# A change to a kernel

A Trainium2 kernel in raw Bass. Each change is traced through the code before it is run; then its result is given, and at the end why.

## The inputs

From the reference program:

~~~python
D_MODEL = 1024
BATCH = 1
SEQ = 256
DEPTH = 2
CHUNK = 64
EXPAND = 2
D_INNER = EXPAND * D_MODEL
POOL_WINDOWS = (2, 4, 8, 16)
N_POOL_GROUPS = len(POOL_WINDOWS)
POOL_GROUP = D_INNER // N_POOL_GROUPS
HGRN_HEAD_DIM = 128
HGRN_HEADS = D_INNER // HGRN_HEAD_DIM
N_MIXERS = 2
N_POOL_LAYERS = (DEPTH + 1) // 2
N_HGRN_LAYERS = DEPTH // 2
EPS = 1e-6
DEPTH_2 = 1
GRID_W = 64
CTX_LEN = 256
HEAD_DIM = 64
ATT_W = D_MODEL // 2
NA_HEADS = ATT_W // HEAD_DIM
NA_ROWS_MAX = 8
NA_COLS = 16
NA_QCOLS = 16
SG_W = D_MODEL // 4
SG_GROUPS = 4
SG_CHUNK = 128
CV_W = D_MODEL // 4
CV_GROUPS = 4
CV_KERNEL = 31
MIX_W = ATT_W + SG_W + CV_W
N_IN = 3 * ATT_W + 2 * SG_W + 2 * CV_W
D_FF = 256 * ((8 * D_MODEL // 3 + 255) // 256)
FFN_KERNEL = 3
NEG_INF = -1e30
_drawn_inputs = setup_inputs
def setup_inputs(seed=0):
    out = dict(first_inputs(seed))
    for name, value in second_inputs(seed + 1).items():
        if name != "x":
            out[name + "_2"] = value
    return out
def setup_inputs(seed=0):
    import zlib
    import numpy as np
    out = dict(_drawn_inputs(seed))
    spreads = {}
    factors = {'norm1_g_2': 5.311,
     'na_rpb_2': 8.0,
     'sg_norm_g_2': 8.0,
     'sg_norm_b_2': 24.314,
     'sg_b_2': 4.881,
     'cv_b_2': 64.0,
     'cv_norm_g_2': 57.764,
     'cv_norm_b_2': 180.524,
     'norm2_g_2': 3.556,
     'ffn_conv_b_2': 23.274}
    for name, (base, spread) in spreads.items():
        noise = np.random.default_rng([zlib.crc32(name.encode()), seed]).standard_normal(out[name].shape)
        drawn = base * np.exp(spread * noise) if base else spread * noise
        out[name] = __import__('jax').numpy.asarray(drawn.astype(out[name].dtype))
    for name, factor in factors.items():
        out[name] = (out[name] * factor).astype(out[name].dtype)
    return out
~~~

## The kernel

This version passes the check below. Parts that the changes do not touch are left out, as marked.

~~~python
from contextlib import ExitStack
import concourse.bass as bass
from concourse import mybir
P = 128
TOK = 256
D = 1024
KD = D // P
INNER = 2048
KI = INNER // P
HEADS = KI
ATT = 512
NA_HEADS = 8
DFF = 2816
KF = DFF // P
GRID = 64
TAPS = 31
UNIT = 2048
RING = 4
RAWS = 5
PAIRS = HEADS // 2
# ... lines 21 to 35 left out
    def up(self, instruction, *key, by=1):
        instruction.then_inc(self.h, by)
        self.n += by
        if key:
            self.table[(self.name,) + key] = self.n
        return self.n
# ... lines 42 to 66 left out
class Kernel:
# ... lines 68 to 84 left out
    def memory(self):
# ... lines 86 to 91 left out
        self.x_tok = new("x_tok", [2, D])
        x_at = self.top
        self.X2 = new("X2", [2, KD, TOK], F32R)
        self.XH, self.XL = self.X2[:, 0], self.X2[:, 1]
        self.ident = new("ident", [P])
        self.ones = new("ones", [P])
# ... lines 98 to 107 left out
        self.nstat = new("nstat", [2, 8])
# ... lines 109 to 122 left out
        self.XN1 = at(46, "XN1", [2, D])
        self.g_row = at(54, "g_row", [D])
# ... lines 125 to 175 left out
        self.h_shift = at(60, "h_shift", [D])
        self.h_gain = at(64, "h_gain", [D])
        self.e_row = at(68, "e_row", [D])
        self.XN3 = at(16, "XN3", [2, D])
        self.last_row = at(24, "last_row", [D])
        self.GP = [at(28 + 2.25 * j, f"GP{j}", [2, TOK + 2]) for j in range(2)]
        self.GC = [at(33 + 2 * j, f"GC{j}", [2, TOK]) for j in range(2)]
        self.FH = [at(37 + 2 * j, f"FH{j}", [2, TOK], F32R) for j in range(2)]
        self.FL = [at(41 + 2 * j, f"FL{j}", [2, TOK], F32R) for j in range(2)]
        self.UU = [at(56 + 2 * j, f"UU{j}", [2, TOK]) for j in range(2)]
        self.Y = at(46, "Y", [2, D])
# ... lines 187 to 189 left out
        bank = self.stack.enter_context
        self.acc = [bank(nc.psum_tensor(f"acc{b}", [P, 512], F32)) for b in range(4)]
        self.misc = [bank(nc.psum_tensor(f"misc{b}", [P, 512], F32)) for b in range(4)]
# ... lines 193 to 198 left out
        self.unit_over = signal("unit_over")
        self.tile_done = signal("tile_done")
        self.acc_free = [signal(f"acc_free{b}") for b in range(4)]
        self.V = signal("vector_step")
        self.A = signal("scalar_step")
        self.G = signal("pool_step")
        self.T = signal("tensor_step")
# ... lines 206 to 220 left out
    def slabs(self):
# ... lines 222 to 293 left out
        self.u_up, self.u_down = [], []
        for i in range(12):
# ... lines 296 to 298 left out
            if i:
                self.u_down.append(slab(0, Unit([w_down[:, 2 * i - 2:2 * i, :]], 2 * i - 2, 0)))
        self.split = -1
    def first(self, u, n=0):
        return self.slab[u][n]
    def load(self, v):
# ... lines 305 to 307 left out
        dst, c = self.raw[j][:, 0:s.width].rearrange("p (k n) -> p k n", k=s.k), 0
        for part in s.parts:
            wide = part.shape[2]
            self.raw_in[j].up(sp.dma_start(dst[:, :, c:c + wide], part), v, by=16)
            c += wide
    def load_piece(self, i):
        s, k = self.unit[0], slice(2 * i, 2 * i + 2)
        dst = self.raw[0][:, 0:s.width].rearrange("p (k n) -> p k n", k=s.k)
        self.piece_in[i].up(self.nc.sync.dma_start(dst[:, k, :], s.parts[0][:, k, :]), 0, by=16)
    def over(self, signal, v):
        self.table[("over", v)] = (signal.name, signal.n)
    def wait_over(self, eng, v):
        name, n = self.table.get(("over", v), ("tile_done", 1))
        eng.wait_ge((self.tile_done if name == "tile_done" else self.unit_over).h, n)
    def hi_piece(self, i):
        act, c = self.nc.scalar, slice(i * UNIT // 2, i * UNIT // 2 + UNIT // 2)
        act.wait_ge(self.piece_in[i].h, self.piece_in[i][0])
        self.hi_done.up(act.activation(self.w_hi[0][:, c], self.raw[0][:, c], ACT.Copy), "piece", i)
    def lo_piece(self, i):
        dve, c = self.nc.vector, slice(i * UNIT // 2, i * UNIT // 2 + UNIT // 2)
# ... lines 328 to 330 left out
    def hi(self, v):
        if v >= len(self.unit):
            return
        act, j, w = self.nc.scalar, v % RAWS, self.unit[v].width
        act.wait_ge(self.raw_in[j].h, self.raw_in[j][v])
        if v >= RING:
            self.wait_over(act, v - RING)
        self.hi_done.up(act.activation(self.w_hi[v % RING][:, 0:w], self.raw[j][:, 0:w], ACT.Copy), v)
# ... lines 339 to 345 left out
    def unit_ready(self, v):
        if v > self.split:
            self.nc.tensor.wait_ge(self.lo_done.h, self.lo_done[v])
            self.split = v
    def weights(self, v):
        s = self.unit[v]
        return [w[:, 0:s.width].rearrange("p (k n) -> p k n", k=s.k)
                for w in (self.w_hi[v % RING], self.w_lo[v % RAWS])]
    def project(self, u, n, col, X, K, ready=None):
        pe, (xh, xl) = self.nc.tensor, X
        t, b, use = self.tiles_of[u][n]
        v = next(v for v in self.slab[u] if self.unit[v].c0 <= col < self.unit[v].c0 + self.unit[v].n)
        (wh, wl), c = self.weights(v), col - self.unit[v].c0
        self.unit_ready(v)
        if use:
            pe.wait_ge(self.acc_free[b].h, use)
        o = self.acc[b][:, 0:TOK]
        for k in range(K):
            if ready:
                ready(k)
            pe.matmul(o, wh[:, k, c:c + P], xh[:, k, :], start=k == 0, stop=False)
            pe.matmul(o, wh[:, k, c:c + P], xl[:, k, :], start=False, stop=False)
            m = pe.matmul(o, wl[:, k, c:c + P], xh[:, k, :], start=False, stop=k == K - 1)
        assert self.tile_done.up(m) == t
        self.over(self.tile_done, v)
    def project_wide(self, u, n, col, ready=None):
        pe, (t, b, use) = self.nc.tensor, self.tiles_of[u][n]
        v = next(v for v in self.slab[u] if self.unit[v].c0 <= col < self.unit[v].c0 + self.unit[v].n)
        (wh, wl), c = self.weights(v), col - self.unit[v].c0
        self.unit_ready(v)
        if use:
            pe.wait_ge(self.acc_free[b].h, use)
        o, low = self.acc[b][:, :].rearrange("p (a t) -> p a t", a=2), self.acc[b][:, 0:TOK]
        for k in range(KD):
# ... lines 380 to 382 left out
            if k < KD - 1:
                pe.matmul(o, wh[:, k, c:c + P], both, start=k == 0, stop=False)
                pe.matmul(low, wl[:, k, c:c + P], self.XH[:, k, :], start=False, stop=False)
            else:
                pe.matmul(low, wl[:, k, c:c + P], self.XH[:, k, :], start=False, stop=False)
                m = pe.matmul(o, wh[:, k, c:c + P], both, start=False, stop=True)
        assert self.tile_done.up(m) == t
        self.over(self.tile_done, v)
    def project_tokens(self, u, tiles, units, col, width, X, ready=None, between=None, K=None):
        pe, (xh, xl) = self.nc.tensor, X
        K = K or sum(self.unit[v].k for v in units)
        for v in units:
            s, (wh, wl) = self.unit[v], self.weights(v)
            first, last = s.k0 == 0, s.k0 + s.k == K
            if v:
                self.unit_ready(v)
            for n in tiles:
# ... lines 400 to 402 left out
                o, ts, c = self.acc[b][:, 0:width], slice(half * P, half * P + P), col - s.c0
                for k in range(s.k):
# ... lines 405 to 408 left out
                    x, y = xh[:, s.k0 + k, ts], xl[:, s.k0 + k, ts]
                    end = last and k == s.k - 1
                    pe.matmul(o, x, wh[:, k, c:c + width], start=first and k == 0, stop=False)
                    pe.matmul(o, x, wl[:, k, c:c + width], start=False, stop=False)
                    m = pe.matmul(o, y, wh[:, k, c:c + width], start=False, stop=end)
                if last:
                    assert self.tile_done.up(m) == t
                    self.over(self.tile_done, v)
            if not last:
                self.unit_over.up(m)
                self.over(self.unit_over, v)
# ... lines 420 to 428 left out
        _, b, use = self.tiles_of[u][n]
# ... lines 430 to 447 left out
    def act_square(self, name, half, src, junk, c=None):
        self.A.up(self.nc.scalar.activation(junk, src, ACT.Square, bias=0.0,
                                            accum_out=self.nstat[:, half, (c or 0):(c or 0) + 1]),
                  "square", name, half, c or 0)
    def dve_part(self, name, half):
        dve = self.nc.vector
        dve.wait_ge(self.A.h, self.A["square", name, half, 0])
        self.V.up(dve.tensor_scalar(self.nstat[:, half, 2:3], self.nstat[:, half, 0:1], 1.0 / D, EPS, ALU.mult,
                                    ALU.add), "part", name, half)
    def act_root(self, name, half, parts=1):
# ... lines 458 to 461 left out
        bias = self.nstat[:, half, 2:3] if parts == 2 else self.eps[:, 0:1]
        self.A.up(act.activation(self.nstat[:, half, 3:4], self.nstat[:, half, parts - 1:parts], ACT.Sqrt, bias=bias,
                                 scale=1.0 / D), "root", name, half)
    def dve_root(self, name, half):
        dve = self.nc.vector
        dve.wait_ge(self.A.h, self.A["root", name, half])
        n = self.V.up(dve.reciprocal(self.nstat[:, half, 4:5], self.nstat[:, half, 3:4]), "rstd", name, half)
        dve.wait_ge(self.V.h, n)
    def dve_scale(self, name, half, src, dst, gain, shift=None, parts=2):
        dve, wide = self.nc.vector, D // parts
        for c in range(parts):
            f = slice(c * wide, c * wide + wide)
            if gain is None and half == 0:
# ... lines 475 to 486 stand in the diff
        return self.misc[self.BANKS_OF.get(name, self.BANKS)[2 * half + c]]
    def pe_turn(self, name, half, c, src):
        pe, n = self.nc.tensor, 2 * half + c
        pe.wait_ge(self.V.h, self.V["scaled", name, half, c])
        if n == 3 and name != "ctx":
            pe.wait_ge(self.V.h, self.V["xl", name, 0, 0])
        for k in range(4):
            m = pe.transpose(self.turn_bank_of(name, half, c)[:, k * P:k * P + P],
                             src[:, half, (4 * c + k) * P:(4 * c + k + 1) * P], self.ident[:, :])
        self.T.up(m, "turned", name, half, c)
# ... lines 497 to 500 left out
    def act_high(self, name, half, c, hi):
        act = self.nc.scalar
        act.wait_ge(self.T.h, self.T["turned", name, half, c])
        self.A.up(act.activation(hi[:, 4 * c:4 * c + 4, half * P:half * P + P], self.turned(name, half, c), ACT.Copy),
                  "xh", name, half, c)
    def dve_low(self, name, half, c, hi, lo):
        dve, k, t = self.nc.vector, slice(4 * c, 4 * c + 4), slice(half * P, half * P + P)
        dve.wait_ge(self.A.h, self.A["xh", name, half, c])
        self.V.up(dve.tensor_tensor(lo[:, k, t], self.turned(name, half, c), hi[:, k, t].bitcast(F32), ALU.subtract),
# ... lines 510 to 515 stand in the diff
    def both_ready(self, name):
        def wait(k):
            if k % 4 == 0:
                self.nc.tensor.wait_ge(self.V.h, self.V["xl", name, 1, k // 4])
        return wait
    def sp_start(self):
        sp, h = self.nc.sync, self.h
        x = h["x"][0].rearrange("(a p) n -> p a n", a=2)
        self.x_in[0].up(sp.dma_start(self.x_tok[:, 0, :], x[:, 0, :]), "x", by=16)
        self.gain_in["first"].up(sp.dma_start(self.g_row[0:1, :], self.spread("norm_g", 0, D, 1)), "all", by=16)
        self.load_piece(0)
        self.x_in[1].up(sp.dma_start(self.x_tok[:, 1, :], x[:, 1, :]), "x", by=16)
# ... lines 528 to 558 left out
        G.up(pool.affine_select(out=ident[:, :], in_=ident[:, :], compare_op=ALU.not_equal, fill=1.0,
                                base=0, pattern=[[-1, P]], channel_multiplier=1), "ident")
# ... lines 561 to 589 left out
    def dve_start(self):
        dve, V = self.nc.vector, self.V
        V.up(dve.memset(self.eps[:, :], EPS), "eps")
        V.up(dve.memset(self.ones[:, :], 1.0), "ones")
        V.up(dve.memset(self.s_pad[:, :, :], 0.0), "s_pad")
        V.up(dve.memset(self.ada[:, :, :], 0.0), "ada_clear")
        z = V.up(dve.memset(self.block64[:, :], 0.0))
        dve.wait_ge(V.h, z)
        V.up(dve.memset(self.block64[0:64, 0:64], 1.0))
        V.up(dve.memset(self.block64[64:P, 64:P], 1.0))
# ... lines 600 to 609 stand in the diff
        self.lo(1)
        dve.wait_ge(self.T.h, self.T["params"])
        for n, w in enumerate(self.TABLES):
            V.up(dve.tensor_copy(self.tables[n][:, :], self.misc[2][:, n * P:n * P + w]), "params")
        self.lo(2)
        dve.wait_ge(self.G.h, self.G["iota"])
        for n in range(4):
            f = V.up(dve.tensor_scalar(self.first_of[:, n, :], self.iota_i[:, :], float(2 << n), 0.5 ** (n + 1),
                                       ALU.min, ALU.mult))
# ... lines 619 to 622 left out
        f = V.up(dve.tensor_tensor(self.band[:, :, 0:16], self.band[:, :, 0:16], self.first_of[:, :, :], ALU.mult))
# ... lines 624 to 639 left out
    def dve_bounds(self):
        dve, V, lb = self.nc.vector, self.V, self.lb
        dve.wait_ge(self.A.h, self.A["bounds"])
        t = V.up(dve.tensor_tensor(lb[:, 2, :], lb[:, 0, :], lb[:, 1, :], ALU.add))
# ... lines 644 to 646 left out
        V.up(dve.tensor_tensor(lb[:, 3, :], lb[:, 0, :], lb[:, 2, :], ALU.mult))
        t = V.up(dve.tensor_tensor(lb[:, 1, :], lb[:, 1, :], lb[:, 2, :], ALU.mult))
        dve.wait_ge(V.h, t)
        t = V.up(dve.tensor_tensor(lb[:, 0, :], lb[:, 3, :], lb[:, 1, :], ALU.add))
# ... lines 651 to 653 left out
        V.up(dve.tensor_scalar(lb[:, 1, :], lb[:, 0, :], -1.0, 1.0, ALU.mult, ALU.add), "lb")
    def act_start(self):
        act, A = self.nc.scalar, self.A
        act.wait_ge(self.V.h, self.V["eps"])
        A.up(act.activation(self.eps[:, 1:2], self.eps[:, 0:1], ACT.Sqrt, bias=0.0))
        for half in range(2):
# ... lines 660 to 672 stand in the diff
        for m in range(2):
            A.up(act.activation(self.s_pad[:, :, m], self.param(("c_2", "c_ctx_2")[m], 0, KD), ACT.Silu, bias=0.0),
                 "silu_c")
        self.hi(3)
    def pe_start(self):
# ... lines 678 to 693 stand in the diff
        for n, w in enumerate(self.TABLES):
            m = pe.transpose(self.misc[2][:, n * P:n * P + w], self.par[n][0:w, :], self.ident[0:w, 0:w])
        self.T.up(m, "params")
    def pe_idle(self, n):
        for _ in range(n):
            self.nc.tensor.matmul(self.misc[1][:, 0:P], self.ident[:, :], self.ident[:, :], start=True, stop=True)
# ... lines 700 to 702 left out
    def ada_load(self, a):
        sp, n = self.nc.sync, self.ada_at(a)
        before = [b for b in range(0 if a < KD else KD, a) if self.ada_at(b) == n]
        if before:
            sp.wait_ge(self.T.h, self.T["ada", before[-1]])
        dst = self.ada_raw[n][:, :]
        if a < 2 * KD:
            src = self.w_ada[:, a % KD, a // KD * UNIT:(a // KD + 1) * UNIT]
        else:
            g, i = divmod(a - 2 * KD, 4)
            src = self.w_ada[:, 2 * i:2 * i + 2, 2 * UNIT + g * 1024:2 * UNIT + g * 1024 + 1024]
            dst = dst.rearrange("p (k n) -> p k n", k=2)
        self.ada_in[n].up(sp.dma_start(dst, src), a, by=16)
    def pe_ada(self, a):
        pe, n = self.nc.tensor, self.ada_at(a)
        if a == 0:
            pe.wait_ge(self.A.h, self.A["silu_c"])
        if a == KD:
            pe.wait_ge(self.A.h, self.A["shift", "in2"])
        if a == 2 * KD:
            pe.wait_ge(self.V.h, self.V["ada", 1])
        if a == 2 * KD + 4:
            pe.wait_ge(self.A.h, self.A["shift", "ffn"])
        pe.wait_ge(self.ada_in[n].h, self.ada_in[n][a])
        for j in range(4):
            if a < 2 * KD:
                k, first, last = a % KD, a % KD == 0, a % KD == KD - 1
                w, bank = self.ada_raw[n][:, j * 512:j * 512 + 512], 1
            else:
                g, i = divmod(a - 2 * KD, 4)
                k, first, last = 2 * i + j % 2, i == 0, i == 3
                w, bank = self.ada_raw[n][:, (j % 2) * 1024 + j // 2 * 512:(j % 2) * 1024 + j // 2 * 512 + 512], (1, 3)[g]
            m = pe.matmul(self.misc[bank][32 * j:32 * j + 32, :], self.s_pad[:, k, :], w, start=first, stop=last)
        self.T.up(m, "ada", a)
    ADA_SUMS = ((KD - 1, 1, 0), (2 * KD - 1, 1, 1), (2 * KD + 3, 1, 2), (2 * KD + 7, 3, 0))
    def dve_ada(self, g):
        dve, (last, bank, n) = self.nc.vector, self.ADA_SUMS[g]
# ... lines 740 to 743 left out
        dve.wait_ge(self.T.h, self.T["ada", last])
        self.V.up(dve.tensor_tensor(self.ada[:, n, :], self.misc[bank][:, :], self.ada[:, n, :], ALU.add), "ada", g)
    def pe_last_rows(self, name, g, banks):
        pe, n = self.nc.tensor, self.ADA_SUMS[g][2]
        pe.wait_ge(self.V.h, self.V["ada", g])
        for c, b in enumerate(banks):
            q = slice(64 * c, 64 * c + 64)
            i = pe.matmul(self.misc[b][:, :], self.sel[q, 0, :], self.ada[q, n, :], start=True, stop=True)
        self.T.up(i, "rows", name)
    def pe_rows(self, name, g, m, js, banks):
# ... lines 754 to 756 left out
        for j, b in zip(js, banks):
            q = slice(32 * j, 32 * j + 32)
# ... lines 759 to 782 left out
    def sp_gather(self, r, r2):
        sp = self.nc.sync
        sp.wait_ge(self.scr_out.h, self.scr_out["rpb"])
        for r2 in (r2, r2 + 1):
            dst = self.BIAS0[64 * (r % 2):64 * (r % 2) + 64, r // 2, :, (3 - r2) * GRID:(4 - r2) * GRID]
            src = bass.AP(self.scratch.tensor, (r2 - r + 7) * P, [[1, 64], [15 * P, NA_HEADS], [1, GRID]])
            self.bias_in.up(sp.dma_start(dst, src), "all", by=16)
# ... lines 790 to 814 left out
    def pe_between(self, v):
        if v == 0:
            self.pe_params()
        if v in self.ADA_STEPS:
            self.pe_ada(self.ADA_STEPS[v])
    def pe_pool(self):
        pe, X = self.nc.tensor, (self.XH, self.XL)
# ... lines 822 to 847 left out
    def act_pool(self):
        act = self.nc.scalar
        for g in range(4):
            u = 3 * g
            self.hi(self.first(u) + RING)
            if g:
                act.wait_ge(self.T.h, self.T["pooled", g - 1, 1])
            for half in range(2):
                b = self.complete(act, u, half)
                self.freed(u, half, act.activation(self.v_tok[:, half, :], self.acc[b][:, :], ACT.Copy))
            self.hi(self.first(u, 1) + RING)
# ... lines 859 to 866 left out
            for n in range(4):
                b = self.complete(act, u + 1, n)
                self.freed(u + 1, n, act.activation(self.sg[:, n, :], self.acc[b][:, 0:TOK], ACT.Silu, bias=0.0))
                if n % 2:
                    self.hi(self.first(u + 1, n // 2) + RING)
# ... lines 872 to 877 left out
            self.hi(self.first(u + 2) + RING)
# ... lines 879 to 881 left out
    def dve_pool(self):
        dve, V = self.nc.vector, self.V
        for g in range(4):
# ... lines 885 to 894 left out
            for n in range(5):
                if n < 4:
                    self.wait_freed(dve, u + 1, n)
                    b = self.complete(dve, u + 2, n)
                    self.freed(u + 2, n, dve.scalar_tensor_tensor(
                        out=self.sg[:, n, :], in0=self.acc[b][:, 0:TOK], scalar=self.param("pool_scale", 4 * g + n),
                        in1=self.sg[:, n, :], op0=ALU.mult, op1=ALU.mult))
# ... lines 902 to 908 left out
                self.dve_bounds()
    def m_ready(self, half, k):
        if half == 0 and k % 4 == 0:
            self.nc.tensor.wait_ge(self.V.h, self.V["m_lo", k + 3])
    def pe_out(self):
        u0 = self.u_pool_out
# ... lines 915 to 925 stand in the diff
        self.gain_in["out"].up(sp.dma_start(self.g_row[:, :], self.spread("norm_g", D, D, P)), "all", by=16)
    def act_out(self):
        act, u0 = self.nc.scalar, self.u_pool_out
        for c in range(2):
            for n in range(3):
                self.hi(self.first(u0 + c, n) + RING)
            for half in range(2):
                self.wait_freed(act, u0 + c, half)
                self.act_square("out", half, self.x_tok[:, half, c * 512:c * 512 + 512],
                                self.XN1[:, half, c * 512:c * 512 + 512], c)
                if c:
                    self.act_root("out", half, 2)
            if c == 0:
                self.hi(self.first(u0, 3) + RING)
                self.A.up(self.nc.scalar.activation(self.eps[:, 1:2], self.eps[:, 0:1], ACT.Sqrt, bias=0.0))
        for half in range(2):
            for c in range(2):
                self.act_high("out", half, c, self.XH)
        self.hi(self.first(u0 + 1, 3) + RING)
    def add_out(self, u, half, c):
        dve, x = self.nc.vector, self.x_tok[:, half, c * 512:c * 512 + 512]
        b = self.complete(dve, u, half)
        self.freed(u, half, dve.tensor_tensor(x, self.acc[b][:, :], x, ALU.add))
    def dve_out(self):
        dve, u0 = self.nc.vector, self.u_pool_out
# ... lines 951 to 961 left out
        self.dve_scale("out", 0, self.x_tok, self.XN1, self.g_row)
        self.add_out(u0 + 1, 1, 1)
        self.dve_low("out", 0, 0, self.XH, self.XL)
        self.dve_root("out", 1)
        self.dve_scale("out", 1, self.x_tok, self.XN1, self.g_row)
        self.dve_low("out", 0, 1, self.XH, self.XL)
        for c in range(2):
            self.dve_low("out", 1, c, self.XH, self.XL)
# ... lines 970 to 982 left out
    def keys_of(self, t, h=None):
        heads = [(TOK, 2)] if h is None else []
# ... lines 985 to 989 left out
    def pe_scores_of(self, p, h):
        pe, QK, KQ, misc, t0 = self.nc.tensor, self.QK[p % 2], self.KQ, self.misc, h * TOK
# ... lines 992 to 994 left out
        else:
            pe.wait_ge(self.V.h, self.V["ada", 0])
            pe.wait_ge(self.V.h, self.V["xl", "out", 1, 1])
        for a in range(2):
            s = slice(t0 + a * P, t0 + a * P + P)
# ... lines 1000 to 1007 left out
        bank, c = self.score_at(7)
# ... lines 1009 to 1011 left out
        dve, V, AT, misc = self.nc.vector, self.V, self.AT[h], self.misc
# ... lines 1013 to 1037 left out
        bank, c = self.score_at(7)
        self.A.up(act.activation(AT[:, 1, :], self.misc[bank][:, c:c + P], ACT.Copy), "exact", p, h)
    def pe_values_of(self, p):
        pe, o, VT = self.nc.tensor, self.misc[3], self.VT
        for half in range(2):
# ... lines 1043 to 1047 left out
        for h in range(2):
            AT, c = self.AT[h], slice((p % 2 * 2 + h) * P, (p % 2 * 2 + h) * P + P)
# ... lines 1050 to 1070 left out
    def dve_gate_of(self, p):
        dve, V = self.nc.vector, self.V
        s = self.SG[:, :, p % 2 * TOK:p % 2 * TOK + TOK]
        for half in range(2):
            self.wait_freed(dve, self.u_wide[p // 2 * 2 + 1], half)
        dve.wait_ge(self.A.h, self.A["head_square", p])
        V.up(dve.tensor_tensor(s, self.misc[3][:, :].rearrange("p (a n) -> p a n", a=2), s, ALU.mult), "o_gated", p)
# ... lines 1078 to 1090 left out
        pe, bank = self.nc.tensor, self.turn_bank(q, r)
# ... lines 1092 to 1103 left out
        act, bank = self.nc.scalar, self.turn_bank(q, r)
# ... lines 1105 to 1110 left out
        dve, bank = self.nc.vector, self.turn_bank(q, r)
# ... lines 1112 to 1121 left out
        dve, V, QK, DD = self.nc.vector, self.V, self.QK[p % 2], self.DD
# ... lines 1123 to 1139 left out
        first = view(DD, 0, (2 * B, TOK // B), (1, B))
# ... lines 1141 to 1173 left out
    def act_hgrn(self):
        act, A, acc = self.nc.scalar, self.A, self.acc
# ... lines 1176 to 1232 left out
        dve, V = self.nc.vector, self.V
# ... lines 1234 to 1258 left out
        for half in range(2):
# ... lines 1260 to 1281 left out
    def pe_out1(self):
        pe, last = self.nc.tensor, PAIRS - 1
# ... lines 1284 to 1290 left out
        pe.wait_ge(self.A.h, self.A["exact", last, 1])
# ... lines 1292 to 1295 left out
        pe.wait_ge(self.V.h, self.V["gain", "ctx"])
# ... lines 1297 to 1301 left out
        pe.wait_ge(self.A.h, self.A["shift", "ctx"])
        self.pe_rows("in2_shift", 0, 0, (0, 1), (0, 1))
        self.pe_out1_part(0, 3, (0,))
        pe.wait_ge(self.V.h, self.V["gain", "in2"])
        pe.wait_ge(self.A.h, self.A["shift", "in2"])
        for half in range(2):
# ... lines 1308 to 1312 left out
        pe.wait_ge(self.V.h, self.V["xl", "ctx", 1, 1])
    def act_shift_rows(self, name, row, bank=0):
# ... lines 1315 to 1327 left out
    def act_out1(self):
        act, u0, last = self.nc.scalar, self.u_hgrn_out, PAIRS - 1
# ... lines 1330 to 1335 left out
        for half in range(2):
# ... lines 1337 to 1347 left out
        for half in range(2):
# ... lines 1349 to 1363 left out
        for half in range(2):
# ... lines 1365 to 1371 left out
    def act_in2_root(self, half):
        act = self.nc.scalar
        act.wait_ge(self.V.h, self.V["scaled", "final", half, 1])
# ... lines 1375 to 1381 left out
    def dve_out1(self):
        dve, u0, last = self.nc.vector, self.u_hgrn_out, PAIRS - 1
# ... lines 1384 to 1394 left out
        dve.wait_ge(self.A.h, self.A["shift", "ctx"])
        for half in range(2):
# ... lines 1397 to 1401 left out
        for half in range(2):
# ... lines 1403 to 1412 left out
        dve.wait_ge(self.A.h, self.A["shift", "in2"])
# ... lines 1414 to 1421 left out
        for half in range(2):
# ... lines 1423 to 1425 left out
    def sp_second(self):
        sp, h, k, up = self.nc.sync, self.h, self.first(self.u_k), self.first(self.u_up[0])
        self.ada_load(KD + 3)
        sp.wait_ge(self.V.h, self.V["scaled", "final", 1, 1])
# ... lines 1430 to 1510 left out
    def act_in2(self):
        act, A, acc = self.nc.scalar, self.A, self.acc
# ... lines 1513 to 1561 left out
        dve, V, u = self.nc.vector, self.V, self.u_cv
# ... lines 1563 to 1573 left out
    def dve_in2(self):
        dve, V, acc = self.nc.vector, self.V, self.acc
# ... lines 1576 to 1618 left out
        V.up(dve.scalar_tensor_tensor(out=caf, in0=self.misc[2][:, :], scalar=-1.0 / 64, in1=caf,
                                      op0=ALU.mult, op1=ALU.add), "cv_mean")
# ... lines 1621 to 1646 left out
    STEPS = NA_HEADS
# ... lines 1648 to 1650 left out
    def pe_scores(self, s):
        pe, j, ts = self.nc.tensor, s // 2, slice(s % 2 * P, s % 2 * P + P)
# ... lines 1653 to 1668 left out
    def pe_values(self, j):
        pe = self.nc.tensor
        t, b, use = self.tiles_of["att"][j]
        pe.wait_ge(self.A.h, self.A["turned", 2 * j + 1, 1])
        pe.wait_ge(self.acc_free[b].h, use)
        for k in range(4):
            for e in range(2):
                m = pe.matmul(self.acc[b][64 * e:64 * e + 64, 0:TOK],
# ... lines 1677 to 1679 left out
    def pe_attention(self):
        pe = self.nc.tensor
        self.pe_ada(12)
# ... lines 1683 to 1687 left out
        for s in range(self.STEPS):
# ... lines 1689 to 1691 left out
            for a in self.ADA_BESIDE[s]:
                self.pe_ada(a)
# ... lines 1694 to 1713 left out
    def act_finish(self, j):
        act, (t, b, _) = self.nc.scalar, self.tiles_of["att"][j]
        act.wait_ge(self.tile_done.h, t)
        self.A.up(act.activation(self.MIXH[:, j, :], self.acc[b][:, 0:TOK], ACT.Copy), "mix", j)
    def act_attention(self):
# ... lines 1719 to 1723 left out
        self.hi(self.first(self.u_q, 1) + RING)
        self.act_turned(self.STEPS - 1)
        self.act_finish(3)
    def dve_softmax(self, s):
        dve, V, j, h = self.nc.vector, self.V, s // 2, s % 2
        dve.wait_ge(self.T.h, self.T["scores", s])
        for e in range(2):
            bias = view(self.BIAS, (h * NA_HEADS + 2 * j + e) * TOK + TOK - 1, (-1, TOK))
            S, n = self.score_bank(s, e), s % 2 * 2 + e
            t = V.up(dve.tensor_tensor(S[:, 0:TOK], S[:, 0:TOK], bias, ALU.add))
            dve.wait_ge(V.h, t)
            V.up(dve.tensor_reduce(self.soft[:, n, 0:1], S[:, :], AX_X, ALU.max, negate=True), "max", s, e)
    def dve_normalize(self, s):
        dve, V, n = self.nc.vector, self.V, s % 2 * 2
# ... lines 1738 to 1740 left out
        for e in range(2):
            V.up(dve.tensor_scalar(self.EE[n + e][:, :], self.EE[n + e][:, :], self.soft[:, n + e, 2:3], None, ALU.mult),
                 "p", s, e)
    def dve_finish(self, j):
        dve, (t, b, use) = self.nc.vector, self.tiles_of["att"][j]
        dve.wait_ge(self.A.h, self.A["mix", j])
        dve.tensor_tensor(self.MIXL[:, j, :], self.acc[b][:, 0:TOK], self.MIXH[:, j, :].bitcast(F32),
                          ALU.subtract).then_inc(self.acc_free[b].h, 1)
    def dve_attention(self):
        dve, V, v = self.nc.vector, self.V, self.first(self.u_out2)
# ... lines 1751 to 1768 left out
    def pe_out2_part(self, half, c, ks):
        pe, u = self.nc.tensor, self.u_out2 + c
        t, b, use = self.tiles_of[u][half]
        o, ts = self.acc[b][:, :], slice(half * P, half * P + P)
        if ks[0] == 4:
            pe.wait_ge(self.acc_free[b].h, use)
        for k in ks:
            v = self.first(u, k // 4)
            (wh, wl), x, y = self.weights(v), self.MIXH[:, k, ts], self.MIXL[:, k, ts]
            self.unit_ready(v)
            if c == 0 and half == 0:
                self.mix_ready(k)
            pe.matmul(o, x, wh[:, k % 4, :], start=k == 4, stop=False)
            pe.matmul(o, x, wl[:, k % 4, :], start=False, stop=False)
            m = pe.matmul(o, y, wh[:, k % 4, :], start=False, stop=k == 3)
            if k == 7 and half == 1:
                self.unit_over.up(m)
                self.over(self.unit_over, v)
        if ks[-1] == 3:
            assert self.tile_done.up(m) == t
            self.over(self.tile_done, self.first(u, 0))
# ... lines 1790 to 1796 left out
    def pe_out2(self):
        pe, last = self.nc.tensor, self.STEPS - 1
        pe.wait_ge(self.A.h, self.A["e", last, 1])
# ... lines 1800 to 1802 left out
        for e in range(2):
            pe.wait_ge(self.A.h, self.A["turned", last, e])
# ... lines 1805 to 1809 left out
        pe.wait_ge(self.A.h, self.A["shift", "ffn"])
# ... lines 1811 to 1813 left out
        for c in range(2):
            self.pe_turn("ffn", 0, c, self.XN3)
        self.pe_out2_part(1, 1, (0, 1, 2, 3))
        for a in range(2 * KD + 4, 3 * KD):
            self.pe_ada(a)
        for c in range(2):
            self.pe_turn("ffn", 1, c, self.XN3)
    def act_out2(self):
        act, u0 = self.nc.scalar, self.u_out2
# ... lines 1823 to 1826 left out
        for c in range(2):
            self.A.up(act.activation(self.h_shift[:, c * 512:c * 512 + 512], self.misc[2 + c][:, :], ACT.Copy),
                      "shift", "ffn")
        self.A.up(act.activation(self.eps[:, 1:2], self.eps[:, 0:1], ACT.Sqrt, bias=0.0))
        for half in range(2):
            for c in range(2):
                f = slice(c * 512, c * 512 + 512)
# ... lines 1834 to 1842 stand in the diff
        for c in range(2):
            self.act_high("ffn", 1, c, self.XH)
        self.hi(self.first(u0 + 1, 0) + RING)
        self.hi(self.first(u0 + 1, 1) + RING)
    def add_scaled(self, u, half, c):
        dve, V, f = self.nc.vector, self.V, slice(c * 512, c * 512 + 512)
        b = self.complete(dve, u, half)
        ins = dve.tensor_tensor(self.Y[:, half, f], self.acc[b][:, :], self.m_row[:, f], ALU.mult)
        self.freed(u, half, ins)
        self.wait_freed(dve, u, half)
        V.up(dve.tensor_tensor(self.x_tok[:, half, f], self.Y[:, half, f], self.x_tok[:, half, f], ALU.add),
             "added", u, half)
    def dve_out2(self):
        dve, V, u0 = self.nc.vector, self.V, self.u_out2
        dve.wait_ge(self.A.h, self.A["m_row"])
# ... lines 1858 to 1874 stand in the diff
        self.dve_ada(3)
        for j in range(2):
            V.up(dve.memset(self.GP[j][:, :, :], 0.0), "gp")
        for n in (2, 3):
            self.lo(self.first(u0) + n + RING)
    def pe_up(self, i):
        for n in range(4):
# ... lines 1882 to 1912 stand in the diff
        for i in range(11):
            u, GP, GC = self.u_up[i], self.GP[i % 2], self.GC[i % 2]
            for f in range(2):
                b = self.complete(act, u, f)
                if i > 1:
                    act.wait_ge(self.V.h, self.V["ffn_tap", i - 2, 2, f])
                A.up(act.activation(GP[:, f, 1:1 + TOK], acc[b][:, 0:TOK], ACT.Copy), "gp", i, f)
            self.hi(self.first(u, 0) + RING)
# ... lines 1921 to 1923 left out
            self.hi(self.first(u, 1) + RING)
            if i == 0:
                act.wait_ge(self.T.h, self.T["rows", "end_gate"])
                for c in range(2):
                    A.up(act.activation(self.e_row[:, c * 512:c * 512 + 512], self.misc[c][:, :], ACT.Copy), "e_row")
            for f in range(2):
# ... lines 1930 to 1932 left out
                A.up(act.activation(self.UU[i % 2][:, f, :], acc[b][:, TOK:2 * TOK], ACT.Copy), "rest", i, f)
            act.wait_ge(self.V.h, self.V["ffn_rest", i, 1])
            if i > 1:
                act.wait_ge(self.unit_over.h, self.unit_over["down", i - 2])
            A.up(act.activation(self.FH[i % 2][:, :, :], GC[:, :, :], ACT.Copy), "f_hi", i)
            if i:
                self.hi(self.first(self.u_down[i - 1]) + RING)
    def dve_ffn(self):
        dve, V, acc = self.nc.vector, self.V, self.acc
        for i in range(11):
            u, GP, GC = self.u_up[i], self.GP[i % 2], self.GC[i % 2]
            if i > 1:
                dve.wait_ge(V.h, V["f_lo", i - 2])
            for tap in range(3):
                for f in range(2):
                    k = 2 * i + f
                    w = self.param("ffn_conv_w_2", KF * tap + k)
                    if tap == 0:
                        dve.wait_ge(self.A.h, self.A["gp", i, f])
                        gp = GP[:, f, 1:1 + TOK]
                        self.freed(u, f, dve.tensor_tensor(gp, gp, acc[self.tiles_of[u][f][1]][:, TOK:2 * TOK], ALU.add))
                        self.wait_freed(dve, u, f)
                        V.up(dve.tensor_scalar(GC[:, f, :], GP[:, f, 0:TOK], w, self.param("ffn_conv_b_2", k),
                                               ALU.mult, ALU.add), "ffn_tap", i, tap, f)
                    else:
                        dve.wait_ge(V.h, V["ffn_tap", i, tap - 1, f])
                        V.up(dve.scalar_tensor_tensor(out=GC[:, f, :], in0=GP[:, f, tap:tap + TOK], scalar=w,
                                                      in1=GC[:, f, :], op0=ALU.mult, op1=ALU.add),
                             "ffn_tap", i, tap, f)
            self.lo(self.first(u, 0) + RING)
            for f in range(2):
                dve.wait_ge(self.A.h, self.A["rest", i, f])
                uu = self.UU[i % 2][:, f, :]
                self.freed(u, 2 + f, dve.tensor_tensor(uu, uu, acc[self.tiles_of[u][2 + f][1]][:, 0:TOK], ALU.add))
                self.wait_freed(dve, u, 2 + f)
                dve.wait_ge(self.A.h, self.A["ffn_silu", i, f])
                V.up(dve.tensor_tensor(GC[:, f, :], GC[:, f, :], uu, ALU.mult), "ffn_rest", i, f)
            self.lo(self.first(u, 1) + RING)
            dve.wait_ge(self.A.h, self.A["f_hi", i])
            V.up(dve.tensor_tensor(self.FL[i % 2][:, :, :], GC[:, :, :], self.FH[i % 2][:, :, :].bitcast(F32),
                                   ALU.subtract), "f_lo", i)
            if i:
                self.lo(self.first(self.u_down[i - 1]) + RING)
    def act_end(self):
        act = self.nc.scalar
        self.A.up(act.activation(self.eps[:, 1:2], self.eps[:, 0:1], ACT.Sqrt, bias=0.0))
        for half in range(2):
            for c in range(2):
                act.wait_ge(self.V.h, self.V["last", half, c])
# ... lines 1982 to 2003 stand in the diff
    def sp_end(self):
        sp = self.nc.sync
        for half in range(2):
            for c in range(2):
                f, by = slice(c * 512, c * 512 + 512), (self.V, self.A)[c]
                sp.wait_ge(by.h, by["scaled", "end", half])
                self.stored.up(sp.dma_start(self.out[0, half * P:half * P + P, f], self.Y[:, half, f]), "all", by=16)
# ... lines 2011 to 2082 left out
~~~

## The check

Each version is built for the chip and then run in the instruction-level simulator with its race detector on. The run must end, and the outputs must be finite and agree with the reference within bounds. A version can fail by a data race, a semaphore race, a deadlock, NaN or inf, wrong values, a read of memory that it has not written, or a refusal by the build. The simulator fills memory that was never written with NaN and refuses most reads of bytes that still belong to an earlier tile.

## Change 1, to the kernel above

~~~diff
--- before.py
+++ after.py
@@ -475,12 +475,24 @@
                 dve.wait_ge(self.T.h, self.T["first_gain", c])
             n = self.V.up(dve.scalar_tensor_tensor(out=dst[:, half, f], in0=src[:, half, f],
                                                    scalar=self.nstat[:, half, 4:5],
-                                                   in1=self.acc[c][:, :] if gain is None else gain[:, f],
+                                                   in1=self.acc[2 + c][:, :] if gain is None else gain[:, f],
                                                    op0=ALU.mult, op1=ALU.mult), "scaled", name, half, c)
             if shift is not None:
                 dve.wait_ge(self.V.h, n)
                 self.V.up(dve.tensor_tensor(dst[:, half, f], dst[:, half, f], shift[:, f], ALU.add),
                           "scaled", name, half, c)
+    def dve_times(self, name, half, c, gain):
+        f = slice(c * 512, c * 512 + 512)
+        self.V.up(self.nc.vector.tensor_tensor(self.Y[:, half, f], self.x_tok[:, half, f], gain[:, f], ALU.mult),
+                  "times", name, half, c)
+    def dve_shifted(self, name, half, dst, shift):
+        dve = self.nc.vector
+        for c in range(2):
+            f = slice(c * 512, c * 512 + 512)
+            dve.wait_ge(self.V.h, self.V["times", name, half, c])
+            self.V.up(dve.scalar_tensor_tensor(out=dst[:, half, f], in0=self.Y[:, half, f],
+                                               scalar=self.nstat[:, half, 4:5], in1=shift[:, f], op0=ALU.mult,
+                                               op1=ALU.add), "scaled", name, half, c)
     BANKS = (0, 2, 3, 0)
     BANKS_OF = {"ctx": (0, 2, 3, 1), "ffn": (2, 0, 1, 2)}
     def turn_bank_of(self, name, half, c):
@@ -510,6 +522,9 @@
                   "xl", name, half, c)
     def half_ready(self, name):
         def wait(half, k):
+            if half == 0 and k == 2:
+                for c in range(2):
+                    self.pe_turn(name, 1, c, self.XN1)
             if k % 4 == 0:
                 self.nc.tensor.wait_ge(self.V.h, self.V["xl", name, half, k // 4])
         return wait
@@ -600,10 +615,10 @@
         self.dve_root("x", 0)
         self.dve_scale("x", 0, self.x_tok, self.XN1, None)
         self.lo_piece(0)
+        for c in range(2):
+            self.dve_low("x", 0, c, self.XH, self.XL)
         self.dve_root("x", 1)
         self.dve_scale("x", 1, self.x_tok, self.XN1, None)
-        for c in range(2):
-            self.dve_low("x", 0, c, self.XH, self.XL)
         self.lo_piece(1)
         for c in range(2):
             self.dve_low("x", 1, c, self.XH, self.XL)
@@ -660,13 +675,9 @@
             act.wait_ge(self.x_in[half].h, self.x_in[half]["x"])
             self.act_square("x", half, self.x_tok[:, half, :], self.XN1[:, half, :])
             self.act_root("x", half)
-            if half == 0:
-                self.hi_piece(0)
-        for half in range(2):
+            self.hi_piece(half)
             for c in range(2):
                 self.act_high("x", half, c, self.XH)
-            if half == 0:
-                self.hi_piece(1)
         self.hi(1)
         self.hi(2)
         act.wait_ge(self.V.h, self.V["params"])
@@ -678,16 +689,14 @@
         pe = self.nc.tensor
         pe.wait_ge(self.G.h, self.G["ident"])
         pe.wait_ge(self.V.h, self.V["ones"])
-        self.pe_idle(8)
+        self.pe_idle(4)
         pe.wait_ge(self.gain_in["first"].h, self.gain_in["first"]["all"])
         for c in range(2):
-            m = pe.matmul(self.acc[c][:, :], self.ones[0:1, :], self.g_row[0:1, c * 512:c * 512 + 512], start=True, stop=True)
+            m = pe.matmul(self.acc[2 + c][:, :], self.ones[0:1, :], self.g_row[0:1, c * 512:c * 512 + 512], start=True, stop=True)
             self.T.up(m, "first_gain", c)
-        for half in range(2):
-            for c in range(2):
-                self.pe_turn("x", half, c, self.XN1)
-            if half == 0:
-                self.pe_idle(6)
+        for c in range(2):
+            self.pe_turn("x", 0, c, self.XN1)
+        self.pe_idle(6)
     def pe_params(self):
         pe = self.nc.tensor
         pe.wait_ge(self.par_in.h, self.par_in["all"])
@@ -915,11 +924,11 @@
         for c in range(2):
             self.project_tokens(u0 + c, (0, 1), self.slab[u0 + c], 0, 512, (self.MH, self.ML),
                                 self.m_ready)
-        for half in range(2):
-            for a in ((5,), (6, 7))[half]:
-                self.pe_ada(a)
-            for c in range(2):
-                self.pe_turn("out", half, c, self.XN1)
+        self.pe_ada(5)
+        for c in range(2):
+            self.pe_turn("out", 0, c, self.XN1)
+        for a in (6, 7):
+            self.pe_ada(a)
     def sp_out(self):
         sp = self.nc.sync
         sp.wait_ge(self.V.h, self.V["scaled", "x", 1, 1])
@@ -1834,9 +1843,9 @@
                 act.wait_ge(self.V.h, self.V["added", u0 + c, half])
                 self.act_square("ffn", half, self.x_tok[:, half, f], self.XN3[:, half, f], c)
                 if half == 1 and c == 0:
-                    self.hi(self.first(u0, 1) + RING)
                     for d in range(2):
                         self.act_high("ffn", 0, d, self.XH)
+                    self.hi(self.first(u0, 1) + RING)
             self.act_root("ffn", half, 2)
             if half == 0:
                 self.hi(self.first(u0, 0) + RING)
@@ -1858,17 +1867,23 @@
         self.add_scaled(u0, 0, 0)
         self.dve_part("ffn", 0)
         self.dve_gain_rows("ffn", self.h_gain, 0)
+        self.dve_times("ffn", 0, 0, self.h_gain)
         self.add_scaled(u0 + 1, 0, 1)
+        dve.wait_ge(V.h, V["added", u0 + 1, 0])
+        self.dve_times("ffn", 0, 1, self.h_gain)
         self.add_scaled(u0, 1, 0)
         self.dve_root("ffn", 0)
-        self.dve_scale("ffn", 0, self.x_tok, self.XN3, self.h_gain, self.h_shift)
+        self.dve_shifted("ffn", 0, self.XN3, self.h_shift)
+        self.dve_times("ffn", 1, 0, self.h_gain)
         self.dve_part("ffn", 1)
         self.lo(self.first(u0, 0) + RING)
         for c in range(2):
             self.dve_low("ffn", 0, c, self.XH, self.XL)
         self.add_scaled(u0 + 1, 1, 1)
+        dve.wait_ge(V.h, V["added", u0 + 1, 1])
+        self.dve_times("ffn", 1, 1, self.h_gain)
         self.dve_root("ffn", 1)
-        self.dve_scale("ffn", 1, self.x_tok, self.XN3, self.h_gain, self.h_shift)
+        self.dve_shifted("ffn", 1, self.XN3, self.h_shift)
         for c in range(2):
             self.dve_low("ffn", 1, c, self.XH, self.XL)
         self.lo(self.first(u0, 1) + RING)
@@ -1882,31 +1897,42 @@
             self.project_wide(self.u_up[i], n, n * P, self.both_ready("ffn") if i == 0 and n == 0 else None)
     def pe_down(self, i):
         pe, v = self.nc.tensor, self.first(self.u_down[i])
-        (wh, wl), xh, xl = self.weights(v), self.FH[i % 2], self.FL[i % 2]
         self.unit_ready(v)
         pe.wait_ge(self.V.h, self.V["f_lo", i])
         if i == 0:
             pe.wait_ge(self.A.h, self.A["e_row"])
         for half in range(2):
-            ts = slice(half * P, half * P + P)
             for c in range(2):
-                o, f = self.misc[2 * half + c][:, :], slice(c * 512, c * 512 + 512)
-                for k in range(2):
-                    pe.matmul(o, xh[:, k, ts], wh[:, k, f], start=i == 0 and k == 0, stop=False)
-                    pe.matmul(o, xh[:, k, ts], wl[:, k, f], start=False, stop=False)
-                    m = pe.matmul(o, xl[:, k, ts], wh[:, k, f], start=False, stop=i == 10 and k == 1)
+                m = self.pe_down_part(i, half, c)
+        self.unit_over.up(m, "down", i)
+        self.over(self.unit_over, v)
+    def pe_down_part(self, i, half, c):
+        pe, v = self.nc.tensor, self.first(self.u_down[i])
+        (wh, wl), xh, xl = self.weights(v), self.FH[i % 2], self.FL[i % 2]
+        o, ts, f = self.misc[2 * half + c][:, :], slice(half * P, half * P + P), slice(c * 512, c * 512 + 512)
+        for k in range(2):
+            pe.matmul(o, xh[:, k, ts], wh[:, k, f], start=i == 0 and k == 0, stop=False)
+            pe.matmul(o, xh[:, k, ts], wl[:, k, f], start=False, stop=False)
+            m = pe.matmul(o, xl[:, k, ts], wh[:, k, f], start=False, stop=i == 10 and k == 1)
+        return m
+    def pe_last_downs(self):
+        pe = self.nc.tensor
+        for half in range(2):
+            for i, c in ((9, 0), (9, 1), (10, 0), (10, 1)) if half == 0 else ((9, 0), (10, 0), (9, 1), (10, 1)):
+                if half == 0 and c == 0:
+                    self.unit_ready(self.first(self.u_down[i]))
+                    pe.wait_ge(self.V.h, self.V["f_lo", i])
+                m = self.pe_down_part(i, half, c)
                 if i == 10:
                     self.T.up(m, "down", half, c)
-        if i < 10:
-            self.unit_over.up(m, "down", i)
-            self.over(self.unit_over, v)
     def pe_ffn(self):
         self.pe_up(0)
         self.pe_last_rows("end_gate", 3, (0, 1))
         for i in range(1, 11):
             self.pe_up(i)
-            self.pe_down(i - 1)
-        self.pe_down(10)
+            if i < 10:
+                self.pe_down(i - 1)
+        self.pe_last_downs()
     def act_ffn(self):
         act, A, acc = self.nc.scalar, self.A, self.acc
         act.wait_ge(self.V.h, self.V["gp"])
@@ -1982,22 +2008,26 @@
                 self.act_square("end", half, self.x_tok[:, half, c * 512:c * 512 + 512], self.XN3[:, half, c * 512:c * 512 + 512], c)
             self.act_root("end", half, 2)
             act.wait_ge(self.V.h, self.V["rstd", "end", half])
+            act.wait_ge(self.V.h, self.V["times", "end", half, 1])
             y = self.Y[:, half, 512:D]
             self.A.up(act.activation(y, y, ACT.Copy, scale=self.nstat[:, half, 4:5]), "scaled", "end", half)
+    def dve_last_sum(self, half, c):
+        dve, V, f = self.nc.vector, self.V, slice(c * 512, c * 512 + 512)
+        x, y = self.x_tok[:, half, f], self.Y[:, half, f]
+        dve.wait_ge(self.T.h, self.T["down", half, c])
+        t = V.up(dve.tensor_tensor(y, self.misc[2 * half + c][:, :], self.e_row[:, f], ALU.mult))
+        dve.wait_ge(V.h, t)
+        t = V.up(dve.tensor_tensor(x, y, x, ALU.add), "last", half, c)
+        dve.wait_ge(V.h, t)
     def dve_end(self):
         dve, V = self.nc.vector, self.V
         dve.wait_ge(self.gain_in["end"].h, self.gain_in["end"]["all"])
         for half in range(2):
-            for c in range(2):
-                f = slice(c * 512, c * 512 + 512)
-                x, y = self.x_tok[:, half, f], self.Y[:, half, f]
-                dve.wait_ge(self.T.h, self.T["down", half, c])
-                t = V.up(dve.tensor_tensor(y, self.misc[2 * half + c][:, :], self.e_row[:, f], ALU.mult))
-                dve.wait_ge(V.h, t)
-                t = V.up(dve.tensor_tensor(x, y, x, ALU.add), "last", half, c)
-                dve.wait_ge(V.h, t)
-                V.up(dve.tensor_tensor(y, x, self.last_row[:, f], ALU.mult))
+            self.dve_last_sum(half, 0)
+            self.dve_times("end", half, 0, self.last_row)
+            self.dve_last_sum(half, 1)
             self.dve_part("end", half)
+            self.dve_times("end", half, 1, self.last_row)
             self.dve_root("end", half)
             y = self.Y[:, half, 0:512]
             V.up(dve.tensor_scalar(y, y, self.nstat[:, half, 4:5], None, ALU.mult), "scaled", "end", half)
~~~

### Trace

1. Hunks in order.
   - `dve_scale`: with `gain is None`, the in1 operand moves from `acc[c]` to `acc[2 + c]`.
   - New `dve_times` and `dve_shifted`: Y, x_tok, nstat column 4, and V keys "times" and "scaled".
   - `half_ready`: the half 1 transposes are issued at `half == 0 and k == 2`.
   - `dve_start`: `dve_low("x", 0, …)` moves ahead of the half 1 root and scale.
   - `act_start`: the two loops become one.
   - `pe_start`: fewer idles, gain matmuls into acc[2] and acc[3], half 1 turns removed.
   - `pe_out`: half 1 turns removed.
   - `act_out2`: act_high moves ahead of one `hi`.
   - `dve_out2`: times/shifted replace dve_scale.
   - `pe_down`: split; new `pe_last_downs` for i = 9 and 10, banks misc[0..3].
   - `pe_ffn`: pe_down(9) and pe_down(10) go into the new function.
   - `act_end`, `dve_end`: a wait on "times", and the last sums split out.

2. Start, possible cycle. PE: ident, ones, gain matmuls, turn x 0 0 and x 0 1, idle, then the first token projection. At half 0, k = 0 it waits for xl x 0 0. DVE reaches it by scale x 0, `lo_piece(0)`, then low x 0. ACT runs square 0, root 0, `hi_piece(0)`, act_high x 0, so the inputs of each stand earlier on every queue. At k = 2 PE runs `pe_turn("x", 1, c)`, which needs scaled x 1. That needs root x 1 on ACT (after act_high x 0) and comes after low x 0 on DVE. Could the second weight piece block it? `lo_piece(1)` needs `hi_piece(1)`, which ACT issues before act_high x 1, and DVE issues it before low x 1. Whichever of the two waits PE meets first at k = 2, both are satisfiable without the half 1 turn. No cycle in the printed lines.

3. Start, banks. Turns use `BANKS = (0, 2, 3, 0)`: half 1 c 0 in misc[3], c 1 in misc[0] again. For n == 3 `pe_turn` waits for `V["xl", name, 0, 0]`, and that subtraction itself waited for xh, so both readers of misc[0] have finished. The transposes fall inside an open accumulation in an acc bank. The Trainium skill's PSUM page says a first-matmul flag clears bits only in its own bank and quadrants, so the acc sum is kept. `pe_params` writes misc[2], last read by low x 0 1. The projection of half 1 waits for a later xl on V, a count reached only after every earlier V increment. Whether the hook follows that tile is in unseen lines.

4. The gain row in acc[2] and acc[3]. Half 1 of x is now scaled while half 0 may be projecting. Would PE overwrite the gain? The visible consumers complete u = 0 as two tiles and u + 1 as four. With acc[0] and acc[1] for the first two tiles, the next writers of acc[2] and acc[3] come after the k = 0 wait for xl x 1 0, later on V than both scaled x 1. The move is what separates the banks. The tile table itself is left out.

5. `act_start` data: square x 1 uses XN1 half 1 as junk, and dve_scale x 1 overwrites it after `dve_root` waited for A root x 1, which follows the square. Halves of XN1 are disjoint, so turning half 0 does not meet it.

6. `pe_out`. Old order: ada 5, turn 0, ada 6 and 7, turn 1. New: the same, with turn 1 moved into the next projection. DVE makes scaled out 1 without PE turn 1, so the turn can start. DVE then sits in dve_low out 1 until PE reaches the turn; PE must first have the first unit of that projection split. ACT issues `self.hi(self.first(u0 + c, n) + RING)` for n = 0..2 before act_high; the DVE `lo` calls and the call of `half_ready("out")` are in left-out lines. This is an open dependence, not a finding.

7. `act_out2`. act_high ffn 0 needs turned ffn 0, hence scaled ffn 0 and A root ffn 0, issued by ACT in the half 0 trip. DVE before scaled ffn 0 needs add_scaled(u0, 1, 0), which needs only PE tiles. The delayed `hi` feeds `lo(first(u0, 1) + RING)`, which DVE issues after low ffn 1. No wait points backward.

8. `dve_out2`, x_tok and Y.
   - Times 0 0: `dve_part` waits for A square ffn 0 0, which waited for added u0 0; so x_tok is written and Y's old reader is done.
   - Times 0 1 and 1 1 have explicit added waits.
   - Times 1 0 follows `dve_root("ffn", 0)`, whose closing wait on rstd lies above added u0 1 on V.
   - `dve_shifted` waits for its times; nstat column 4 is covered by the root's wait; h_shift by A root, which ACT issues after A shift.
   - XN3 was square's junk; root is after the square.
   
   All operands are SBUF fp32 with a [P,1] scalar.

9. `dve_out2`, h_gain. `dve_gain_rows("ffn", self.h_gain, 0)` writes h_gain on VectorE and `dve_times("ffn", 0, 0, self.h_gain)` reads it next with no wait of its own. The VectorE page says the DRAIN after every DVE op does not make a same-engine read after write safe; with nothing else between the two, a wait or an explicit drain is needed here. Formerly `dve_root` waited on V in between. Whether dve_gain_rows ends with a wait on its own V increment is in left-out lines, so this stays the chief doubt. Times 0 1 has the later added wait, which covers it.

10. `pe_last_downs`. Half 0: (9,0) waits for its unit and f_lo 9, (9,1), (10,0) waits for its unit and f_lo 10, (10,1). Half 1: (9,0), (10,0), (9,1), (10,1). Each of the four banks gets i = 9 then 10; only i = 0 starts, only i = 10, k = 1 stops. FH and FL parities are 1 and 0, so neither overwrites the other. FH for i = 10 waits for `unit_over["down", 8]`, still raised by pe_down(8). Key 9 is gone; the largest i - 2 is 8. The final units are up 10 (two), down 9, down 10; down 10 reuses the w_hi slot of down 8, whose `over` remains. DVE's lo for down 9 follows f_lo 10 and depends on no last down.

11. `dve_end`. The sum waits between product and add, and after the add, so `dve_times` reads finished x and overwrites a Y already read. ACT adds `V["times", "end", half, 1]` before scaling columns 512 to 1023. DVE's scaling of 0 to 511 follows rstd, later than times 0. misc[2·half + c] is read after T down for that bank while PE writes others; no bank is shared.

12. Weighing. No printed line yields a certain fault. The riskiest new access printed in full is PE's half 1 transpose into misc[0], closed by `pe.wait_ge(self.V.h, self.V["xl", name, 0, 0])`. Left over are the h_gain read of step 9 (a data race, if its writer does not wait) and step 6 (a deadlock, if the splits come later). The forecast is a pass with those doubts.

Verdict before the run: it passes the check (chance of passing: 72 in 100).

### Result

The version passed the check. It also gave the right result on a Trainium2 chip.

## Why change 1 passed

A near version failed with a data race:

~~~text
PsumBankConflict: PSUM bank conflict (core 0): DVE READ(acc0) and the earlier PE WRITE(acc0) both use PSUM bank 0, partitions 0-31, and nothing orders them: the earlier instruction is PE instruction #26 and engine DVE is only synchronized with PE instructions through #14.
Prior Instruction I-574 :  PE Matmult out=[dt.float32@acc0_set:[[512, 128], [1, 512]]] in=[dt.float32r@w_hi0_59_set+512:[[2048, 128], [1, 512]], dt.float32r@X2_64_set+2304:[[4096, 128], [1, 128]]] start_tensor_calc=False stop_tensor_calc=False tile_size=(128, 128) tile_position=(0, 0) 
[cut]
~~~

From that version to this one:

~~~diff
--- before.py
+++ after.py
@@ -476,5 +476,5 @@
             n = self.V.up(dve.scalar_tensor_tensor(out=dst[:, half, f], in0=src[:, half, f],
                                                    scalar=self.nstat[:, half, 4:5],
-                                                   in1=self.acc[c][:, :] if gain is None else gain[:, f],
+                                                   in1=self.acc[2 + c][:, :] if gain is None else gain[:, f],
                                                    op0=ALU.mult, op1=ALU.mult), "scaled", name, half, c)
             if shift is not None:
@@ -693,5 +693,5 @@
         pe.wait_ge(self.gain_in["first"].h, self.gain_in["first"]["all"])
         for c in range(2):
-            m = pe.matmul(self.acc[c][:, :], self.ones[0:1, :], self.g_row[0:1, c * 512:c * 512 + 512], start=True, stop=True)
+            m = pe.matmul(self.acc[2 + c][:, :], self.ones[0:1, :], self.g_row[0:1, c * 512:c * 512 + 512], start=True, stop=True)
             self.T.up(m, "first_gain", c)
         for c in range(2):
~~~

The easiest place to break was the gain row of the first norm. It is broadcast into PSUM by PE and read by DVE as in1 of `dve_scale` for both halves. After the change the half 1 transposes are issued inside the first projection, at `half == 0 and k == 2`, so matmuls of half 0 are issued before DVE has necessarily finished scaling half 1. In the near version the gain stood in `self.acc[c]`. The message shows DVE READ(acc0) against the earlier PE WRITE(acc0), a Matmult from w_hi0 and X2 into acc0. DVE was synchronized with PE only through #14, and the write is #26. Likely the read is the half 1 scale, whose only printed PE wait, `first_gain`, is taken at half 0.

`self.acc[2 + c]` in both the matmul and the scale puts the gain in other banks than the one that message names. The rule, from the message and the PSUM page, is that two engines may not touch one bank and quadrant unordered. The old order protected `acc[c]`: PE issued `pe_turn("x", half, c, self.XN1)` for both halves, each waiting for `scaled`, before any projection. Which tiles later write acc[2] and acc[3] depends on a table not printed.

The trace in hindsight. The forecast was right. Step 4 decided it: it asked whether PE would overwrite the gain and found that the move separates the banks. It rested partly on a guess, the tile table being left out; the message confirms that an early projection matmul writes acc0. In step 10, "DVE's lo for down 9 follows f_lo 10" is false: the call after f_lo at i = 10, `lo(self.first(self.u_down[9]) + RING)`, names a unit four past down 9, beyond the last unit, down 10. With the unit order that step 10 itself gives (down 8, up 10 twice, down 9, down 10), down 9 is split at i = 9 by `self.lo(self.first(u, 1) + RING)`, ahead of f_lo 9. Its conclusion, that this split depends on no last down, still holds. Steps 6 and 9 rested on left-out lines. The pass settles, for the simulator, that no deadlock arises from the moved half 1 turn and that the h_gain read is ordered; the correct chip result is consistent with both but does not prove the ordering.

To carry over. When a PE wait is moved into a running projection, recheck each PSUM bank whose reader that wait had been holding PE back from, and confirm the projection's first tiles use other banks.
